# A change to a kernel

A Trainium2 kernel in raw Bass. Each change is traced through the code before it is run; then its result is given, and at the end why.

## The inputs

From the reference program:

~~~python
D_MODEL = 1024
BATCH = 1
SEQ = 256
DEPTH = 1
HEAD_DIM = 64
A_HEADS = 8
B_HEADS = 8
IDX_HEADS = 8
IDX_DIM = 64
DILATED_PATTERNS = ((128, 1), (512, 4), (2048, 16))
TOPK_MAX = 256
D_A = A_HEADS * HEAD_DIM
D_B = B_HEADS * HEAD_DIM
D_FF = ((8 * D_MODEL + 767) // 768) * 256
ROPE_THETA = 10000.0
RMS_EPS = 1e-6
BLOCK = 128
ATTN_SCALE = HEAD_DIM ** -0.5
IDX_SCALE = (IDX_DIM ** -0.5) * (IDX_HEADS ** -0.5)
IN_SPLITS = (D_A, D_A, D_A, D_B, HEAD_DIM, HEAD_DIM, IDX_HEADS * IDX_DIM, IDX_DIM, IDX_HEADS, D_MODEL, D_MODEL)
IN_OFFSETS = tuple(int(o) for o in np.cumsum(IN_SPLITS)[:-1])
D_IN = int(sum(IN_SPLITS))
MIX_WIDTH = D_MODEL
N_HEADS = (MIX_WIDTH // 2) // HEAD_DIM
N_KV_HEADS = 2
ATTN_WIDTH = N_HEADS * HEAD_DIM
KV_WIDTH = N_KV_HEADS * HEAD_DIM
CONV_CH = MIX_WIDTH - ATTN_WIDTH
CONV_GROUPS = CONV_CH // HEAD_DIM
CONV_W = 31
IN_WIDTH = ATTN_WIDTH + 2 * KV_WIDTH + 2 * CONV_CH
Q_BLOCK = 128
GRID_W = 64
ROPE_AXIS_DIM = HEAD_DIM // 2
def setup_inputs(seed=0):
    out = dict(first_inputs(seed))
    for name, value in second_inputs(seed + 1).items():
        if name != "x":
            out[name + "_2"] = value
    return out
def setup_inputs(seed=0):
    import zlib
    import numpy as np
    out = dict(_drawn_inputs(seed))
    spreads = {}
    factors = {'norm1_g_2': 3.384,
     'q_norm_g_2': 8.0,
     'k_norm_g_2': 8.0,
     'conv_b_2': 15.24,
     'conv_ln_g_2': 13.416,
     'conv_ln_b_2': 24.819,
     'norm2_g_2': 10.3,
     'final_g_2': 8.218}
    for name, (base, spread) in spreads.items():
        noise = np.random.default_rng([zlib.crc32(name.encode()), seed]).standard_normal(out[name].shape)
        drawn = base * np.exp(spread * noise) if base else spread * noise
        out[name] = __import__('jax').numpy.asarray(drawn.astype(out[name].dtype))
    for name, factor in factors.items():
        out[name] = (out[name] * factor).astype(out[name].dtype)
    return out
~~~

## The kernel

This version passes the check below. Parts that the changes do not touch are left out, as marked.

~~~python
from contextlib import ExitStack
import numpy as np
import concourse.bass as bass
from concourse import mybir
F32 = mybir.dt.float32
F32R = mybir.dt.float32r
U32 = mybir.dt.uint32
ALU = mybir.AluOpType
ACT = mybir.ActivationFunctionType
AX_X = mybir.AxisListType.X
P = 128
T = 256
TT = T // P
D = 1024
KD = D // P
HD = 64
NH = 8
FF = 2816
KF = FF // P
TOPK = 64
TAPS = 31
PAD = (TAPS - 1) // 2
POOL_TAPS = 16
# ... lines 24 to 35 left out
NNORM = 6
# ... lines 37 to 44 left out
GRANULES = (["qi0", "qi1", "small", "qb0", "qb1", "qa0", "qa1", "ka0", "ka1", "va0", "va1"]
# ... lines 46 to 53 left out
def slot_source(n):
    name = GRANULES[n]
    kind, i = name[:-1], name[-1:]
    if kind not in WIDE:
        return None
    i, first = int(i), n - int(i)
# ... lines 60 to 76 left out
C_ID, C_COS, C_SIN, C_ACOS, C_ASIN = 0, 128, 256, 384, 512
# ... lines 78 to 110 left out
class Psum:
# ... lines 112 to 114 left out
        self.at, self.order, self.uses, self.turn = {}, [], [0] * 8, dict.fromkeys(self.POOLS, 0)
        self.started = 0
    def plan(self, pool, name, bank=None):
        if bank is None:
            bank = self.POOLS[pool][self.turn[pool] % len(self.POOLS[pool])]
            self.turn[pool] += 1
        self.at[name] = (bank, self.uses[bank])
        self.order.append(name)
        self.uses[bank] += 1
    def bank(self, name):
        return self.banks[self.at[name][0]]
    def start(self, pe, name, freed=None):
        assert self.order[self.started] == name, (self.order[self.started], name)
        self.started += 1
        b, n = self.at[name]
        if freed:
            pe.wait_ge(*freed)
        elif n:
            pe.wait_ge(self.emptied[b], n)
        return self.banks[b]
    def fill(self, ins, name):
        ins.then_inc(self.filled[self.at[name][0]], 1)
    def full(self, eng, name):
        b, n = self.at[name]
        eng.wait_ge(self.filled[b], n + 1)
        return self.banks[b]
    def empty(self, ins, name, uses=1):
        ins.then_inc(self.emptied[self.at[name][0]], uses)
    def copied(self, eng, name):
        b, n = self.at[name]
        eng.wait_ge(self.emptied[b], n + 1)
def units(kind):
    return [(kind, t, j) for t in range(TT) for j in range(NH // 2)]
def pair_of(j):
    h = 4 * (j // 2) + j % 2
    return (h, h + 2)
IDX_UNITS = [(0, (0, 2, 4, 6)), (0, (1, 3, 5, 7))] + [(1, pair_of(j)) for j in range(NH // 2)]
SCORED_AHEAD = (("A", 0), ("A", 1), ("B", 0), ("B", 1), ("G", 0), ("G", 1))
PAIRED = "ABG"
GATE_STEPS = {"A": (0, 2, 4, 6, 8), "B": (1, 4, 8), "G": ()}
def gate_beside(kind, s):
    if s in GATE_STEPS[kind]:
        return GATE_STEPS[kind].index(s) + (len(GATE_STEPS["A"]) if kind == "B" else 0)
    return None
def scored_at(kind, s):
    if kind in PAIRED:
# ... lines 161 to 163 left out
    return [u for u in steps if u < len(units(kind)) and (kind, u) not in SCORED_AHEAD]
# ... lines 165 to 168 left out
    pieces = [(t, half) for half in range(2) for t in range(TT)]
    return sorted(pieces) if i == 2 else pieces
def nkeys(kind, t):
# ... lines 172 to 177 stand in the diff
    return ("match", h, t) if h < 2 else ("match", h)
def plan_psum(ps):
    def norm(i, banks=None):
# ... lines 181 to 183 left out
    def attention(kind):
        for s in range(len(units(kind)) + 2):
            for u in scored_at(kind, s):
                ps.plan("S", ("scores",) + units(kind)[u])
            if gate_beside(kind, s) is not None:
                ps.plan("D", ("gate", gate_beside(kind, s)))
            if (kind, s) == ("A", 0):
                for u in range(2):
# ... lines 192 to 211 stand in the diff
            ps.plan("D", (block, t))
    for t in range(TT):
        ps.plan("T", ("turn", "qi", t))
    ps.plan("T", ("turn", "k"))
    for t in range(TT):
        ps.plan("D", ("qa", t))
    for t in range(TT):
        ps.plan("T", ("turn", "qb", t))
    for n in range(2):
        ps.plan("S", ("index", n))
    for t in range(TT):
        ps.plan("D", ("ka", t))
    for n in range(2, 4):
        ps.plan("S", ("index", n))
    for t in range(TT):
        ps.plan("T", ("turn", "qa", t))
    for n in range(4, 6):
        ps.plan("S", ("index", n))
    for t in range(TT):
        ps.plan("D", ("va", t))
    for t in range(TT):
        ps.plan("T", ("turn", "ka", t))
    attention("A")
    attention("B")
# ... lines 236 to 243 left out
    for i, chunk in enumerate(chunks):
        ps.plan(None, chunk, bank=FF_BANKS[i % len(FF_BANKS)])
# ... lines 246 to 261 left out
    ps.plan("T", ("turn", "k2"))
    ps.plan("T", ("turn", "q2", 0))
    ps.plan("T", ("turn", "q2", 1))
    for u in range(2):
        ps.plan("S", ("scores",) + units("G")[u])
    attention("G")
    ps.plan(None, ("out2", 0, 0), bank=0)
    ps.plan(None, ("out2", 0, 1), bank=2)
# ... lines 270 to 276 stand in the diff
    ps.plan(None, ("norm", 3, 1, 0), bank=5)
    ps.plan(None, ("query", 1, 0), bank=2)
    ps.plan(None, ("norm", 3, 1, 1), bank=0)
# ... lines 280 to 283 left out
    ps.turn["D"] = 0
# ... lines 285 to 291 left out
def kernel_body(nc, x_in, stream, consts_in, params_in, norm_final, norm2_g, final_g,
                           peer_u, peer_v, out):
    with ExitStack() as ctx:
        def sb(name, shape, dt=F32):
            return ctx.enter_context(nc.sbuf_tensor(name, shape, dt))
        def sem(name):
            return ctx.enter_context(nc.semaphore(name))
        slab = sb("slab", [P, SLAB])
        base = slab_base(nc, slab)
        def at(name, col, shape, dt=F32):
            assert col + int(np.prod(shape[1:])) <= SLAB, name
            return nc.alloc_sbuf_tensor_at(name, shape, dt, offset=base + 4 * col)
# ... lines 304 to 336 left out
        w0 = x0 + 10 * D
        halves_of_late = {3: (w0 + D, w0 + 3 * D), 4: (x0 + 3 * D, w0 + 6 * D + 512)}
        half_query = {h: [at(f"raw_late{h}_{i}", col, [P, GRAIN // 2]) for i, col in enumerate(cols)] for h, cols in halves_of_late.items()}
        query_w = {h: raw[(NSPLIT + h) % RING] for h in range(RING)}
        query_w |= {5 + i: at(f"raw_late{5 + i}", col, [P, GRAIN]) for i, col in enumerate(late_cols)}
# ... lines 342 to 348 left out
        u_rows = [at(f"u_row{i}", col, [P, D]) for i, col in enumerate(u_cols)]
        v_rows = [at(f"v_row{i}", col, [P, D]) for i, col in enumerate(v_cols)]
        assert RING == 3 and len(set(u_cols + v_cols)) == 4 * BATCHES
        assert r0 + 2048 + 128 + 256 <= x0
        X = at("residual", x0, [P, TT, D])
# ... lines 354 to 359 left out
        yT_hi = at("yT_hi", x0 + 8 * D, [P, KD, T], F32R)
        hT_whole = at("hT_whole", x0 + 4 * D, [P, KD, T])
# ... lines 362 to 380 stand in the diff
        gain2 = sb("gain2", [P, D])
        tmp = gain2[:, :].rearrange("p (b n) -> p b n", b=2)
# ... lines 383 to 385 left out
        var = sb("var", [P, 2 * NNORM])
# ... lines 387 to 394 left out
        rden = sb("rden", [P, 3, TT, NH])
# ... lines 396 to 399 left out
        c0 = w0 + 5 * D + 2 * NKEY
# ... lines 401 to 420 left out
        def table(at, t, n=HD):
# ... lines 422 to 425 left out
        for b in range(6):
            banks.append(ctx.enter_context(nc.psum_tensor(f"bank{b}", [P, 512], F32)))
        hn_tile = ctx.enter_context(nc.psum_tensor("bank6_7", [P, 1024], F32))
        banks += [hn_tile[:, 0:512], hn_tile[:, 512:1024]]
        y_bank = banks[7]
        ps = Psum(banks, filled, emptied)
# ... lines 432 to 450 left out
        rotated_done = sem("rotated_done")
        relu_used = sem("relu_used")
# ... lines 453 to 459 stand in the diff
        high_done = sem("high_done")
        split_done = sem("split_done")
# ... lines 462 to 525 left out
        def _(sp):
            def load(n):
                r, source = n % RING, slot_source(n)
                if source is None:
                    sp.dma_start(raw[r][:, :], stream[n]).then_inc(weight_in[r], 16)
                    return
                first, half = source
                sp.dma_start(raw[r][:, :].rearrange("p (g n) -> p g n", g=2),
                             stream[first:first + 2, :, half * D:(half + 1) * D].rearrange("g p n -> p g n")).then_inc(weight_in[r], 16)
            sp.dma_start(X[:, 0, :], x_in[0:P, :]).then_inc(x_in_done[0], 16)
            sp.dma_start(consts[:, 0:P], consts_in[:, 0:P]).then_inc(ident_done, 16)
            sp.dma_start(X[:, 1, :], x_in[P:2 * P, :]).then_inc(x_in_done[1], 16)
            load(0)
            sp.dma_start(params[:, :], params_in).then_inc(consts_done, 16)
            load(1)
            sp.dma_start(consts[:, P:], consts_in[:, P:]).then_inc(tables_done, 16)
            load(2)
            def load_query(h):
                if h in half_query:
                    for half, home in enumerate(half_query[h]):
                        sp.dma_start(home[:, :], stream[NSPLIT + h, :, half * GRAIN // 2:(half + 1) * GRAIN // 2]).then_inc(late_weight_in[h - RING], 16)
                    return
                sp.dma_start(query_w[h][:, :], stream[NSPLIT + h]).then_inc(
                    weight_in[(NSPLIT + h) % RING] if h < RING else late_weight_in[h - RING], 16)
            for n in range(RING, NSPLIT):
                sp.wait_ge(split_done, n - RING + 1)
                load(n)
                if GRANULES[n] == "wp2":
                    ps.full(sp, ("conv", 3))
                    load_query(5)
                    load_query(4)
            for h in range(RING):
# ... lines 558 to 564 stand in the diff
                load_query(h)
            sp.wait_ge(last_in, 16)
            for half in range(2):
                cols = slice(half * 512, (half + 1) * 512)
                sp.wait_ge(fout_done, half + 1)
                sp.dma_start(out[0:P, cols], X[:, 0, cols]).then_inc(out_done, 16)
            for half in (1, 0):
                cols = slice(half * 512, (half + 1) * 512)
                sp.wait_ge(tile1_out if half == 0 else fout_done, 1 if half == 0 else 3)
                sp.dma_start(out[P:2 * P, cols], X[:, 1, cols]).then_inc(out_done, 16)
            sp.wait_ge(out_done, 2 * 16 * TT)
        @block.tensor
        def _(pe):
            mm = nc.tensor.matmul
            parts_read = [0]
            def mm3(out_ap, left, right, first, last, resumed=False):
                mm(out_ap, left[0], right[0], start=first, stop=False, skip_group_check=resumed)
                mm(out_ap, left[0], right[1], start=False, stop=False, skip_group_check=resumed)
                return mm(out_ap, left[1], right[0], start=False, stop=last, skip_group_check=resumed)
# ... lines 584 to 698 left out
            def pair_of_ff(name, j, fresh=None):
                w = granule(f"{name}{j}", KD)
                for chunks in halves_of(fresh):
                    for c in range(2):
                        bank = ps.start(pe, (name, j, c)) if chunks[0] == 0 else ps.bank((name, j, c))
                        for k in chunks:
                            high, low = cut(w, everything, k, slice(c * P, c * P + P))
                            mm(bank[:, :].rearrange("p (s t) -> p s t", s=2), high, hT_both[:, :, k, :], start=k == 0, stop=False,
                               skip_group_check=True)
# ... lines 708 to 710 left out
            def turn(source, name, n):
                bank = ps.start(pe, name)
                for c in range(n):
                    ins = nc.tensor.transpose(bank[:, c * P:(c + 1) * P], source(c), ident)
                ps.fill(ins, name)
# ... lines 716 to 729 left out
            def index_unit(n):
                t, heads = IDX_UNITS[n]
                nk = (t + 1) * P
                bank = ps.start(pe, ("index", n))
                for i, h in enumerate(heads):
                    rows = slice(HD * (h % 2), HD * (h % 2) + HD)
                    ins = mm(bank[:, i * nk:(i + 1) * nk], qT["qi"][rows, h // 2, t * P:(t + 1) * P],
                             kT[rows, 0, 0:nk], start=True, stop=True)
                ps.fill(ins, ("index", n))
            for t in range(TT):
                ps.copied(pe, ("turn", "qi", t))
            ps.copied(pe, ("turn", "k"))
            def index_pair(first):
                for n in range(first, first + 2):
# ... lines 744 to 750 left out
            def scores(kind, index, queries, key_of, s):
                _, t, j = units(kind)[s]
                nk = nkeys(kind, t) * P
                if kind == "G" and j == 0:
                    ps.copied(pe, ("turn", "q2", t))
                freed = (exp_done, 8 * index + s - 1) if kind == "G" and s >= 2 else None
                bank = ps.start(pe, ("scores",) + units(kind)[s], freed=freed)
                for i, h in enumerate(pair_of(j)):
                    rows = slice(HD * (h % 2), HD * (h % 2) + HD)
# ... lines 760 to 766 stand in the diff
                        scores(kind, index, queries, key_of, u)
                    f = gate_beside(kind, s)
                    if f is not None:
                        pair(f"gate{f}", ("gate", f), between=first_scores if s == 0 else None)
                    if kind == "G" and s == 8:
                        mean_of_conv(1)
                    if 1 <= s < 9:
                        _, t, j = todo[s - 1]
                        nb = nkeys(kind, t)
                        pe.wait_ge(exp_done, 8 * index + s)
# ... lines 777 to 806 stand in the diff
                    pe.wait_ge(conv_done, 1)
                else:
                    pe.wait_ge(parts_added, 1)
                    ps.copied(pe, ("taps",))
                for c in range(2 * half, 2 * half + 2):
                    ins = mm(ps.bank(("mean",))[:, 0:T], mean_w, conv_a[:, c, :], start=c == 0, stop=c == CC - 1)
                if half == 1:
                    ps.fill(ins, ("mean",))
            def var_of_conv(t):
                bank = ps.start(pe, ("var", t))
                pe.wait_ge(square_done, t + 1)
                for c in range(CC):
                    ins = mm(bank[:, 0:P], mean_w, conv_b[:, c, t * P:(t + 1) * P], start=c == 0, stop=c == CC - 1)
                ps.fill(ins, ("var", t))
            def taps(steps):
                for i in steps:
                    if i == 0:
                        pe.wait_ge(tap_diag_done, 1)
                        ps.copied(pe, ("conv", 3))
                        ps.start(pe, ("taps",))
                    ins = mm(ps.bank(("taps",))[:, 0:T], tap_diag[i], conv_in[:, 3, TAPS - PE_TAPS + i:TAPS - PE_TAPS + i + T],
# ... lines 828 to 836 stand in the diff
                    for t in range(TT):
                        ps.copied(pe, ("turn", name, t))
                for t in range(TT):
                    ps.copied(pe, ("va", t))
                for t in range(TT):
                    ps.copied(pe, ("turn", "qb", t))
                for u in range(2):
                    scores("A", 0, qT["qa"], keys_of_a, u)
            def first_scores_of_b():
# ... lines 846 to 852 stand in the diff
                bank = ps.start(pe, ("up", c))
                for i in range(2):
                    if c == 0:
                        for t in range(TT):
                            ps.copied(pe, ("y", "AB"[i], t))
                    part = [x[:, 4 * i:4 * i + 4, :] for x in w]
                    ins = channels(bank, i, part, (c % 2) * P, yT, range(4 * i, 4 * i + 4), 4 * i)
                ps.fill(ins, ("up", c))
            def merged_half(half):
                for c in range(4 * half, 4 * half + 4):
                    ps.copied(pe, ("up", c))
# ... lines 864 to 870 left out
            def down_part(j, t, half):
                w = parts_of(f"dn{j}", 2)
                bank = ps.start(pe, ("down", t, half)) if j == 0 else ps.bank(("down", t, half))
                for i in range(2):
                    k = 2 * j + i
                    ins = mm3(bank[:, :], cut((ff_hi, ff_lo), everything, k, slice(t * P, (t + 1) * P)),
                              cut(w, everything, i, slice(half * 512, (half + 1) * 512)), k == 0, k == KF - 1)
# ... lines 878 to 881 left out
            last = KF // 2 - 1
# ... lines 883 to 942 left out
            def out_products(q, t, *parts):
                n, first, last = GRANULES.index(f"wp{q}"), q // 2 == 0, q // 2 == 1
# ... lines 945 to 990 left out
            def query_of_head(h):
                w = query_weights(h)
                bank = ps.start(pe, ("query", h))
                for c in range(2):
                    for k in range(KD):
                        ins = mm(bank[:, c * T:(c + 1) * T], w(k, slice(c * P, (c + 1) * P)), hT_whole[:, k, :], start=k == 0, stop=k == KD - 1)
                ps.fill(ins, ("query", h))
            def score_tile(bank, h, t, at):
                for i in range(2):
                    ins = mm(bank[:, at + i * NKEY:at + (i + 1) * NKEY], query[:, h % 2, i, t * P:(t + 1) * P], keysT[:, i, :],
                             start=True, stop=True)
                return ins
            def tile_scores(h, t, freed=None):
                ps.copied(pe, ("query", h, t))
                ps.fill(score_tile(ps.start(pe, ("match", h, t), freed=freed), h, t, 0), ("match", h, t))
            def head_scores(h):
                ps.copied(pe, ("query", h))
# ... lines 1008 to 1010 left out
                ps.fill(ins, ("match", h))
            ps.copied(pe, ("y", "G", 0))
# ... lines 1013 to 1019 left out
            ps.fill(out_products(2, 0, "low tokens"), ("out2", 0, 0))
            high_tokens(3, 0)
# ... lines 1022 to 1028 stand in the diff
                ps.start(pe, ("out2", 1, q))
                done = high_tokens(q, 1)
                if q == 1:
                    done.then_inc(low_read, 1)
            ps.copied(pe, ("y", "G", 1))
# ... lines 1034 to 1036 left out
            for q in (2, 3):
# ... lines 1038 to 1040 left out
                ps.fill(out_products(q, 1, "low tokens"), ("out2", 1, q % 2))
# ... lines 1042 to 1095 left out
        def _(act):
# ... lines 1097 to 1112 left out
            def root_of_sums(n):
                activation(column(root, n), sumsq[:, 1, n:n + 1], ACT.Sqrt, scale=1.0 / D,
                           bias=column(var, n)).then_inc(root_done, 1)
# ... lines 1116 to 1134 left out
            def both_sums():
                warm(ACT.Sqrt)
                for t, half in halves_in_order("down"):
                    first, second = TT * 2 + t, TT * 3 + t
# ... lines 1139 to 1151 left out
                    if half == 0:
                        settle(activation(column(var, second), sumsq[:, 0, second:second + 1], ACT.Identity, scale=1.0 / D,
                                          bias=column(var, second)))
                    else:
                        root_of_sums(second)
                        root_of_sums(first)
            prepared = [0]
            def prepare(name, ahead=RING - 1):
                while prepared[0] <= min(GRANULES.index(name) + ahead, NSPLIT - 1):
                    n = prepared[0]
                    act.wait_ge(weight_in[n % RING], 16 * (n // RING + 1))
                    if parts_slot(n) == RING:
                        ps.full(act, ("taps",))
                        ps.full(act, ("scores",) + units("G")[-1])
                    elif n >= RING:
                        was_read(act, n - RING)
                    activation(w_hi[parts_slot(n)][:, :], raw[n % RING][:, :], ACT.Copy).then_inc(high_done, 1)
                    prepared[0] += 1
            def high_of_norm(i, halves=range(2)):
                for piece, (t, half) in enumerate(norm_pieces(i)):
                    if half not in halves or (i, t) == (2, 0):
                        continue
                    if i == 2 and (t, half) == (1, 0):
                        prepare("conv1", 0)
                    act.wait_ge(ht_full, 4 * i + piece + 1)
# ... lines 1177 to 1183 stand in the diff
                bank = ps.full(act, name)
                ps.empty(activation(out_ap, bank[:, :].rearrange("p (c t) -> p c t", c=4), ACT.Copy, scale=scale), name)
            def index_relu(n):
# ... lines 1187 to 1189 left out
                ps.empty(activation(relu[:, n % 2, :], bank[:, :], ACT.Relu), ("index", n))
            def attention(kind, index, base):
                todo = units(kind)
                for s in range(len(todo) + 1):
                    if s < len(todo):
                        _, t, j = todo[s]
                        nk = nkeys(kind, t) * P
                        act.wait_ge(max_done, 8 * index + s + 1)
                        if s >= 2:
                            ps.full(act, ("probs",) + todo[s - 2])
                        for i, h in enumerate(pair_of(j)):
                            source = ps.bank(("scores",) + todo[s]) if kind == "G" else S_sb[:, s % 2, :]
                            ins = activation(E_sb[:, s % 2, i * nk:(i + 1) * nk], source[:, i * nk:(i + 1) * nk], ACT.Exp,
                                             bias=negmax[:, index, t, h:h + 1],
                                             accum_out=den[:, index, t, h:h + 1])
# ... lines 1205 to 1215 stand in the diff
                    if f is not None:
                        prepare(f"gate{f}")
                        bank = ps.full(act, ("gate", f))
                        ps.empty(activation(gates[:, 2 * f:2 * f + 2, :], bank[:, :].rearrange("p (c t) -> p c t", c=2),
                                            ACT.Copy), ("gate", f))
                    if s >= 1:
# ... lines 1222 to 1236 stand in the diff
                        act.wait_ge(center_done, 1)
                    else:
                        ps.copied(act, ("mean",))
                    mine = slice(t * P, (t + 1) * P)
                    activation(conv_b[:, :, mine], conv_a[:, :, mine], ACT.Square).then_inc(square_done, 1)
            def sigmoid_of_gates(half):
                for f in (4, 5) if half == 0 else (6, 7):
                    ps.copied(act, ("gate", f))
# ... lines 1245 to 1251 left out
            for t in range(TT):
                copy_turned(("turn", "qi", t), qT["qi"][:, :, t * P:(t + 1) * P])
            name = ("turn", "k")
            ps.empty(activation(kT[:, :, :].rearrange("p w t -> p (w t)"), ps.full(act, name)[:, :], ACT.Copy), name)
            prepare("qa1")
            for t in range(TT):
                copy_turned(("turn", "qb", t), qT["qb"][:, :, t * P:(t + 1) * P])
# ... lines 1259 to 1278 left out
            for c in range(KD):
                act.wait_ge(merged_sum, c + 1)
                activation(merged_hi[:, c, :], ps.bank(("up", c))[:, 0:T], ACT.Copy).then_inc(merged_high, 1)
# ... lines 1282 to 1285 left out
            for t in range(TT):
                act.wait_ge(normed, 2 * TT + 3 * t + 1)
                activation(xs[:, t, 512:1024], X[:, t, 512:1024], ACT.Copy, scale=column(rstd, TT + t)).then_inc(normed_on_act, 1)
# ... lines 1289 to 1291 left out
            def high_of_ff(j):
                act.wait_ge(ff_full, j + 1)
                activation(ff_hi[:, 2 * j:2 * j + 2, :], full[:, j % 4, :].rearrange("p (c t) -> p c t", c=2),
                           ACT.Copy).then_inc(ff_high, 1)
# ... lines 1296 to 1311 left out
            def head_roots(n):
# ... lines 1313 to 1318 left out
                if n == 0:
                    act.wait_ge(final_rstd, 1)
                    activation(X[:, 0, :], hn[:, 0, :], ACT.Copy, scale=column(rstd, TT * 2)).then_inc(x_scaled, 1)
# ... lines 1322 to 1331 left out
            activation(X[:, 1, :], hn[:, 1, :], ACT.Copy, scale=column(rstd, TT * 2 + 1)).then_inc(x_scaled, 1)
# ... lines 1333 to 1340 left out
            name = ("turn", "k2")
            ps.empty(activation(kT[:, :, :].rearrange("p w t -> p (w t)"), ps.full(act, name)[:, :], ACT.Copy), name)
            for t in range(TT):
                copy_turned(("turn", "q2", t), qT["q2"][:, :, t * P:(t + 1) * P], SCALE)
# ... lines 1345 to 1347 left out
            attention("G", 2, 0)
            for t in range(TT):
                mine = slice(t * P, (t + 1) * P)
                ps.copied(act, ("var", t))
                activation(rstd_c[:, 1, mine], rstd_c[:, 0, mine], ACT.Sqrt).then_inc(lroot_done, 1)
            warm(ACT.Silu)
            for t in range(TT):
                mine = slice(t * P, (t + 1) * P)
                act.wait_ge(lnorm_done, t + 1)
                for c in range(CC):
                    ins = activation(conv_b[:, c, mine], conv_a[:, c, mine], ACT.Silu,
                                     bias=params[:, G_CONV + 2 * CC + c:G_CONV + 2 * CC + c + 1],
# ... lines 1360 to 1365 stand in the diff
                for half in range(2):
                    ps.copied(act, ("out2", t, half))
# ... lines 1368 to 1371 left out
            def copy_query_tile(h, t):
                bank = ps.full(act, ("query", h, t))
                ps.empty(activation(query[:, h, :, t * P:(t + 1) * P], bank[:, 0:2 * P].rearrange("p (w t) -> p w t", w=2), ACT.Copy),
                         ("query", h, t))
            def copy_match_tile(h, t):
                bank = ps.full(act, ("match", h, t))
                act.wait_ge(rstd_done, t + 1)
                activation(match[:, t * NH + h, :], bank[:, 0:2 * NKEY], ACT.Copy, scale=column(rstd, TT * 4 + t)).then_inc(match_done, 1)
            def copy_query(h):
                bank = ps.full(act, ("query", h))
                ps.full(act, ("match", h - 2) if h > 3 else ("match", h - 2, 1))
                ps.empty(activation(query[:, h % 2, :, :], bank[:, :].rearrange("p (w t) -> p w t", w=2), ACT.Copy), ("query", h))
            def copy_match(h):
                bank = ps.full(act, ("match", h))
                for t in range(TT):
                    ins = activation(match[:, t * NH + h, :], bank[:, t * 2 * NKEY:(t + 1) * 2 * NKEY], ACT.Copy,
                                     scale=column(rstd, TT * 4 + t))
                ins.then_inc(match_done, 1 if h < NH - 1 else 1 + TT * NH)
            def expert_exp_and_gelu(g, b, first=False):
                act.wait_ge(experts_ready, g + 1)
                activation(c_exp[:, b, :], c_top[:, b, :], ACT.Exp, bias=c_neg[:, b, :], scale=column(rstd, TT * 4) if first else 1.0,
# ... lines 1393 to 1415 left out
            for h in range(2, NH):
# ... lines 1417 to 1422 left out
                if h == 2:
                    act.wait_ge(gain2_done, 16)
                    activation(hn[:, 1, :], gain3, ACT.Copy).then_inc(gain_kept, 1)
# ... lines 1426 to 1451 left out
            activation(X[:, 1, 0:512], hn[:, 1, 0:512], ACT.Copy, scale=column(rstd, TT * 5 + 1)).then_inc(tile1_out, 1)
        @block.vector
        def _(dve):
# ... lines 1455 to 1474 left out
            def each(ap, n, width):
                return ap.unsqueeze(2).broadcast_to([P, n, width])
# ... lines 1477 to 1491 left out
            def gain_of_norm(i, half, t):
# ... lines 1493 to 1495 left out
                v.tensor_tensor(turned, turned, each(params[:, at:at + 4], 4, P), ALU.mult).then_inc(ht_full, 1)
# ... lines 1497 to 1553 left out
            def index_sum(n):
                t, heads = IDX_UNITS[n]
# ... lines 1556 to 1587 left out
            left = {c: list(range(first, TAPS - away)) for c, first, away in
# ... lines 1589 to 1611 left out
            def attention(kind, index, bias):
                todo = units(kind)
                for s in range(len(todo)):
# ... lines 1615 to 1622 stand in the diff
                        v.tensor_reduce(pair, bank[:, 0:2 * nk].rearrange("p (h n) -> p h n", h=2), AX_X, ALU.max,
                                        negate=True).then_inc(max_done, 1)
                    else:
# ... lines 1626 to 1630 left out
                        ps.empty(v.scalar_tensor_tensor(scaled, bank[:, 0:2 * nk].rearrange("p (h n) -> p h n", h=2), SCALE,
                                                        row(bias(t)[:, 0:nk], 2, nk), ALU.mult, ALU.add), name)
                        ps.copied(dve, name)
                        v.tensor_reduce(pair, scaled, AX_X, ALU.max, negate=True).then_inc(max_done, 1)
                    if kind == "A":
                        for _ in range(TOPK // 8 // (NH // 2)):
# ... lines 1637 to 1639 left out
                    if kind == "G":
                        if s == 7:
                            score_bank_read(todo[6])
                        conv_taps(6)
                        if s == 7:
                            conv_end()
# ... lines 1646 to 1658 stand in the diff
            def score_bank_read(unit):
                _, t, j = unit
                name = ("scores",) + unit
                dve.wait_ge(exp_done, 8 * 2 + 4 * t + j + 1)
                ps.empty(v.memset(flag[:, :], 0.0), name, NH // 2)
                ps.copied(dve, name)
            def conv_end():
# ... lines 1666 to 1670 left out
                ps.empty(v.tensor_tensor(conv_a[:, 3, :], conv_a[:, 3, :], bank[:, 0:T], ALU.add), ("taps",))
            def center_conv():
                bank = ps.full(dve, ("mean",))
                for t in range(TT):
                    mine = slice(t * P, (t + 1) * P)
# ... lines 1676 to 1678 left out
                    else:
                        ps.empty(ins, ("mean",))
            def low_of_y(kind, index, t):
                base = 4 if kind == "B" else 0
                where = (slice(None), slice(base, base + 4), slice(t * P, (t + 1) * P))
# ... lines 1684 to 1698 stand in the diff
                dve.wait_ge(merged_high, c + 1)
                ps.empty(v.tensor_tensor(merged_lo[:, c, :], ps.bank(("up", c))[:, 0:T], merged_hi[:, c, :].bitcast(F32),
                                         ALU.subtract), ("up", c))
# ... lines 1702 to 1749 left out
            for t in range(TT):
                for w in range(2):
# ... lines 1752 to 1754 left out
                    last = v.tensor_tensor(four(turn_tab[:, t, 2 * w + 1, :]), four(table(C_ASIN, t)),
# ... lines 1756 to 1767 left out
            def down_part(t, half):
                residual("down", parts=[(t, half)],
                         then=lambda t, cols: v.tensor_tensor(hn[:, t, cols], X[:, t, cols], gain2[:, cols], ALU.mult).then_inc(gained, 1))
# ... lines 1771 to 1848 left out
            attention("G", 2, None)
            for t in range(TT):
                bank = ps.full(dve, ("var", t))
                ps.empty(v.tensor_scalar(rstd_c[:, 0, t * P:(t + 1) * P], bank[:, 0:P], EPS, None, ALU.add), ("var", t))
            def layer_norm(t):
                mine = slice(t * P, (t + 1) * P)
                dve.wait_ge(lroot_done, t + 1)
                settle(v.reciprocal(rstd_c[:, 0, mine], rstd_c[:, 1, mine]))
                if t:
                    ps.copied(dve, ("mean",))
                v.tensor_tensor(conv_a[:, :, mine], conv_a[:, :, mine], row(rstd_c[:, 0, mine], CC, P), ALU.mult).then_inc(lnorm_done, 1)
            def low_of_conv(t):
                mine = slice(t * P, (t + 1) * P)
                dve.wait_ge(conv_high, t + 1)
# ... lines 1863 to 1871 stand in the diff
                at = G_NORM + 8 * 3 + 4 * half
                ps.empty(v.tensor_tensor(hT_whole[:, 4 * half:4 * half + 4, t * P:(t + 1) * P],
                                         bank[:, :].rearrange("p (c t) -> p c t", c=4), each(params[:, at:at + 4], 4, P), ALU.mult), name)
# ... lines 1875 to 1883 left out
            first_scores = ps.bank(("match", 0, 0))
            lists = [(first_scores[:, w * NKEY:(w + 1) * NKEY], s_top[:, w, :], s_work[:, 1, w, :], s_idx[:, 0, w, :]) for w in range(2)]
# ... lines 1886 to 2127 left out
        def _(pool):
# ... lines 2129 to 2143 left out
            before = GRANULES.index("wp0") + 1
# ... lines 2145 to 2155 left out
            for tap in range(TAPS - POOL_TAPS, TAPS):
                first = tap == TAPS - POOL_TAPS
# ... lines 2158 to 2171 left out
            def gather(table_in, rows, arrived, b, m, last=None, pair=(0, 1)):
                named = expert if table_in is peer_u else expert_v
                for i in pair:
                    nc.gpsimd.indirect_dma_start(
                        rows[2 * m + i][:, :], None, table_in,
                        bass.IndirectOffsetOnAxis(ap=named[:, b, 2 * m + i:2 * m + i + 1], axis=0)).then_inc(arrived[m] if i == 0 or last is None else last, 16)
# ... lines 2178 to 2258 left out
def kernel(**inputs):
# ... lines 2260 to 2264 left out
    qa, ka, va, qb, kb, vb, qi, ki, wi, ga, gb = [w_in[:, ofs[i]:ofs[i + 1]] for i in range(11)]
# ... lines 2266 to 2285 left out
    cols = lambda x: x.reshape(-1, P).T
# ... lines 2287 to 2305 left out
~~~

## The check

Each version is built for the chip and then run in the instruction-level simulator with its race detector on. The run must end, and the outputs must be finite and agree with the reference within bounds. A version can fail by a data race, a semaphore race, a deadlock, NaN or inf, wrong values, a read of memory that it has not written, or a refusal by the build. The simulator fills memory that was never written with NaN and refuses most reads of bytes that still belong to an earlier tile. The race detector takes semaphore waits and drains, with what follows from them, as order. Queue order serves between TensorE's matmuls and transposes, except in the row-tile case below; on another engine it does not order a compute instruction's write after an earlier compute instruction's read, whatever the distance. It also counts as data races, when nothing orders them, two engines on one PSUM bank and 32-partition quadrant, reads included; two matmuls from different row tiles of one tiling mode into one bank and quadrant; and two Pool instructions in which different Q7 cores both read or both write the same 16 partitions, the cores being counted from each operand's start partition. A wait on an engine's compute instruction covers its earlier compute instructions. Most reads of SBUF or PSUM bytes last written under another tensor's name are refused, padding included.

## Change 1, to the kernel above

~~~diff
--- before.py
+++ after.py
@@ -172,6 +172,8 @@
     return TT if kind == "G" else t + 1
 def scored_after(h):
     return [h - 1] + ([h] if h == NH - 1 else [])
+VALUES_AT = {3: 0, 5: 2, 8: 4, 9: 6}
+FACTOR_AT = {6: 0, 9: 1}
 def turned_back(h, t=None):
     return ("query", h, t) if h < 2 else ("query", h)
 def scores_of(h, t=None):
@@ -192,20 +194,20 @@
                     ps.plan("S", ("scores",) + units(kind)[u])
             if 1 <= s < 9:
                 ps.plan("T", ("probs",) + units(kind)[s - 1])
-            if s == 7:
-                ps.plan("T", ("y", kind, 0))
+            if s in FACTOR_AT:
+                ps.plan("T", ("factor", kind, FACTOR_AT[s]))
+            if s in (3, 8):
+                ps.plan(None, ("y", kind, s // 8), bank=7)
             if kind == "G" and s == 0:
                 ps.plan(None, ("taps",), bank=1)
             if kind == "G" and s == 7:
                 ps.plan(None, ("mean",), bank=3)
-        if kind == "G":
-            for t in range(TT):
-                ps.plan(None, ("var", t), bank=3 + t)
-        else:
-            if kind == "A":
-                for u in range(2):
-                    ps.plan("S", ("scores",) + units("B")[u])
-            ps.plan("T", ("y", kind, 1))
+            if kind == "G" and s == 8:
+                for t in range(TT):
+                    ps.plan(None, ("var", t), bank=3 + t)
+        if kind == "A":
+            for u in range(2):
+                ps.plan("S", ("scores",) + units("B")[u])
     norm(0)
     for block in ("qi", "small", "qb"):
         for t in range(TT):
@@ -270,7 +272,6 @@
     ps.plan(None, ("norm", 3, 0, 0), bank=5)
     ps.plan(None, ("query", 0, 0), bank=0)
     ps.plan(None, ("norm", 3, 0, 1), bank=3)
-    ps.plan(None, ("y", "G", 1), bank=6)
     ps.plan(None, ("match", 0, 0), bank=3)
     ps.plan(None, ("out2", 1, 1), bank=4)
     ps.plan(None, ("out2", 1, 0), bank=1)
@@ -362,19 +363,20 @@
         hn = at("hn", x0 + 8 * D, [P, TT, D])
         S_sb = at("S_sb", w0, [P, 2, 512])
         E_sb = at("E_sb", w0 + D, [P, 2, 512])
-        PT = at("PT", w0 + 2 * D, [P, 2, 512])
+        PT = at("PT", w0 + 2 * D, [P, 4, 512])
         merged_lo = at("merged_lo", w0, [P, KD, T], F32R)
         relu = at("relu", w0 + 3 * D, [P, 2, 512])
         score = at("score", w0 + 4 * D, [P, TT, T])
         selected = at("selected", w0 + 4 * D + 512, [P, TT, T])
         conv_p = at("conv_p", w0 + 4 * D, [P, T])
         conv_m = at("conv_m", w0 + 4 * D + T, [P, T])
-        y_tok = at("y_tok", w0 + 5 * D, [P, 512])
+        rden_wide = at("rden_wide", w0 + 5 * D, [P, NH, HD])
         ff_lo = at("ff_lo", w0, [P, KF, T], F32R)
         match = at("match", w0, [P, TT * NH + 1, 2 * NKEY])
         query = at("query", w0 + 4 * D + 2 * NKEY, [P, 2, 2, T])
         assert w0 + 5 * D + 512 + 2 * D <= SLAB
         full = at("full", w0 + 5 * D + 512, [P, 4, 512])
+        rden_rows = full[:, 1, :]
         hot = full[:, 0, :].rearrange("p (w a b) -> p w a b", w=2, b=ETOP)
         consts = sb("consts", [P, NCONST])
         params = sb("params", [P, NPARAM])
@@ -453,7 +455,8 @@
         max_done = sem("max_done")
         exp_done = sem("exp_done")
         pv_done = sem("pv_done")
-        y_emptied = sem("y_emptied")
+        factor_done = sem("softmax_factors_done")
+        y_scaled = sem("y_scaled")
         gate_done = sem("gate_done")
         part_read = sem("part_read")
         low_read = sem("low_out_weights_read")
@@ -558,7 +561,7 @@
                 sp.wait_ge(split_done, NSPLIT + h - RING + 1)
                 load_query(h)
                 if h == 0:
-                    ps.full(sp, ("probs",) + units("G")[-1])
+                    ps.full(sp, ("y", "G", 1))
                     load_query(3)
             sp.wait_ge(conv_out, 2)
             for h in (6, 7):
@@ -760,7 +763,7 @@
                     ins = mm(bank[:, i * nk:(i + 1) * nk], queries[rows, h // 2, t * P:(t + 1) * P],
                              key_of(h)[rows, 0:nk], start=True, stop=True)
                 ps.fill(ins, ("scores",) + units(kind)[s])
-            def attention(kind, index, queries, key_of, value_of, in_front_of_last_turn=None, first_scores=None):
+            def attention(kind, index, queries, key_of, value_of, then=None, first_scores=None):
                 todo = units(kind)
                 for s in range(len(todo) + 2):
                     for u in scored_at(kind, s):
@@ -777,30 +780,40 @@
                         turn(lambda c: E_sb[:, (s - 1) % 2, c * P:(c + 1) * P], ("probs",) + todo[s - 1], 2 * nb)
                     if kind == "G" and s == 7:
                         taps(range(sum(TAPS_AT[:s]), PE_TAPS))
-                    if s == 7:
-                        turn_y(kind, index, 0)
                     if kind == "G" and s == 9:
                         for t in range(TT):
                             var_of_conv(t)
-                    if s >= 2:
-                        _, t, j = todo[s - 2]
-                        nb = nkeys(kind, t)
-                        ps.copied(pe, ("probs",) + todo[s - 2])
-                        if j == 0 and 2 * index + t:
-                            pe.wait_ge(y_emptied, 2 * index + t)
-                        for i, h in enumerate(pair_of(j)):
-                            for kb in range(nb):
-                                ins = mm(y_bank[:, h * HD:(h + 1) * HD], PT[:, (s - 2) % 2, (i * nb + kb) * P:(i * nb + kb + 1) * P],
-                                         value_of(kb, h), start=kb == 0, stop=kb == nb - 1)
-                        ins.then_inc(pv_done, 1)
+                    if s in FACTOR_AT:
+                        turn_factors(kind, index, FACTOR_AT[s])
+                    if s in VALUES_AT:
+                        weighted_values(kind, VALUES_AT[s], value_of)
                     if kind == "G" and s < len(TAPS_AT) - 1:
                         taps(range(sum(TAPS_AT[:s]), sum(TAPS_AT[:s + 1])))
                     if kind == "G" and s == 7:
                         mean_of_conv(0)
-                if kind != "G":
-                    if in_front_of_last_turn:
-                        in_front_of_last_turn()
-                    turn_y(kind, index, 1)
+                if then:
+                    then()
+            def weighted_values(kind, first, value_of):
+                _, t, j = units(kind)[first]
+                nb = nkeys(kind, t)
+                bank = ps.bank(("y", kind, t)) if j else ps.start(pe, ("y", kind, t))
+                for u in (first, first + 1):
+                    ps.copied(pe, ("probs",) + units(kind)[u])
+                for heads in ((0,), (1,)) if kind == "A" else ((0, 1),):
+                    cols = slice((j + heads[0]) * P, (j + heads[-1] + 1) * P)
+                    for kb in range(nb):
+                        for odd in range(2):
+                            probs = PT[:, (first + odd) % 4, 0:2 * nb * P].rearrange("p (i b n) -> p i b n", i=2, b=nb)
+                            ins = mm(bank[odd * HD:(odd + 1) * HD, cols].rearrange("p (i n) -> p i n", i=len(heads)),
+                                     value_of(kb, pair_of(j + odd)[heads[0]]), probs[:, heads[0]:heads[-1] + 1, kb, :],
+                                     start=kb == 0, stop=kb == nb - 1, skip_group_check=True)
+                if j:
+                    ps.fill(ins, ("y", kind, t))
+                else:
+                    ins.then_inc(pv_done, 1)
+            def turn_factors(kind, index, t):
+                pe.wait_ge(factor_done, 2 * index + t + 1)
+                turn(lambda c: rden_wide[:, 2 * c:2 * c + 2, :].rearrange("p h n -> p (h n)"), ("factor", kind, t), 4)
             def mean_of_conv(half):
                 if half == 0:
                     ps.start(pe, ("mean",))
@@ -828,9 +841,6 @@
                              start=i == 0, stop=i == PE_TAPS - 1)
                     if i == PE_TAPS - 1:
                         ps.fill(ins, ("taps",))
-            def turn_y(kind, index, t):
-                pe.wait_ge(y_emptied, 2 * index + t + 1)
-                turn(lambda c: y_tok[:, c * P:(c + 1) * P], ("y", kind, t), 4)
             keys_of_a = lambda h: qT["ka"][:, h // 2, :]
             def first_scores_of_a():
                 for name in ("qa", "ka"):
@@ -846,7 +856,7 @@
                 for u in range(2):
                     scores("B", 1, qT["qb"], lambda h: kT[:, 1, :], u)
             attention("A", 0, qT["qa"], keys_of_a, lambda kb, h: va[:, kb, h * HD:(h + 1) * HD], first_scores=first_scores_of_a,
-                      in_front_of_last_turn=first_scores_of_b)
+                      then=first_scores_of_b)
             attention("B", 1, qT["qb"], lambda h: kT[:, 1, :], lambda kb, h: vb[:, kb, :])
             for c in range(KD):
                 w = granule(f"up{c // 2}", KD)
@@ -1022,7 +1032,6 @@
             turn_of_out(0, 0)
             ps.fill(out_products(3, 0, "low tokens"), ("out2", 0, 1))
             query_of_tile(0, 0, fresh=True, between=lambda: turn_of_out(0, 1))
-            turn_y("G", 2, 1)
             tile_scores(0, 0)
             pe.wait_ge(y_high, 2 * 2 + 2)
             for q in (1, 0):
@@ -1177,7 +1186,8 @@
                     activation(hT_hi[:, 4 * half:4 * half + 4, t * P:(t + 1) * P],
                                ps.bank(("norm", i, t, half))[:, :].rearrange("p (c t) -> p c t", c=4), ACT.Copy).then_inc(ht_high, 1)
             def high_of_y(kind, base, t):
-                bank = ps.full(act, ("y", kind, t))
+                bank = ps.bank(("y", kind, t))
+                act.wait_ge(y_scaled, 2 * "ABG".index(kind) + t + 1)
                 activation(yT_hi[:, base:base + 4, t * P:(t + 1) * P], bank[:, :].rearrange("p (c t) -> p c t", c=4),
                            ACT.Copy).then_inc(y_high, 1)
             def copy_turned(name, out_ap, scale=1.0):
@@ -1205,11 +1215,11 @@
                         ins.then_inc(exp_done, 1)
                     if (kind, s) == ("B", 0):
                         high_of_y("A", 0, 1)
+                    if s == 7:
+                        high_of_y(kind, base, 0)
                     if s == 8:
                         if kind == "G":
                             warm(ACT.Sqrt)
-                        high_of_y(kind, base, 0)
-                        if kind == "G":
                             prepare("wp3", 0)
                             squares_of_conv()
                     f = gate_beside(kind, s)
@@ -1222,15 +1232,30 @@
                         name = ("probs",) + todo[s - 1]
                         n = 2 * nkeys(kind, todo[s - 1][1]) * P
                         bank = ps.full(act, name)
-                        if s >= 3:
-                            act.wait_ge(pv_done, 8 * index + s - 2)
-                        ps.empty(activation(PT[:, (s - 1) % 2, 0:n], bank[:, 0:n], ACT.Copy), name)
+                        if index or s > 4:
+                            probs_used(8 * index + s - 1 - 4)
+                        ps.empty(activation(PT[:, (s - 1) % 4, 0:n], bank[:, 0:n], ACT.Copy), name)
+                    if s == 6 or (s == 8 and kind != "G"):
+                        copy_factor(kind, s // 8)
                     if kind == "G" and s in (1, 2):
                         prepare(f"wp{s}", 0)
                 if kind == "B":
                     prepare("gate7", RING)
                 if kind == "B":
                     high_of_y(kind, base, 1)
+            def probs_used(unit):
+                kind, t, last = "ABG"[unit // 8], unit // 4 % 2, unit // 2 % 2
+                if last:
+                    ps.full(act, ("y", kind, t))
+                else:
+                    act.wait_ge(pv_done, 2 * (unit // 8) + t + 1)
+            def copy_factor(kind, t):
+                name = ("factor", kind, t)
+                bank = ps.full(act, name)
+                before = 2 * "ABG".index(kind) + t
+                if before:
+                    act.wait_ge(y_scaled, before)
+                ps.empty(activation(rden_rows, bank[:, :], ACT.Copy), name)
             def squares_of_conv():
                 for t in range(TT):
                     if t == 0:
@@ -1360,6 +1385,8 @@
                                      scale=params[:, G_CONV + CC + c:G_CONV + CC + c + 1])
                 settle(ins)
                 activation(yT_hi[:, CC:2 * CC, mine], conv_b[:, :, mine], ACT.Copy).then_inc(conv_high, 1)
+                if t == 0:
+                    copy_factor("G", 1)
             act.dma_start(gain3, norm2_g).then_inc(gain2_done, 16)
             def sums_of_tile(t):
                 n = TT * 4 + t
@@ -1615,8 +1642,8 @@
                     _, t, j = todo[s]
                     nk = nkeys(kind, t) * P
                     name = ("scores",) + todo[s]
-                    if s == 6 and kind != "A":
-                        normalise(kind, index, 0)
+                    if s == 5:
+                        factors_of(kind, index, 0)
                     bank = ps.full(dve, name)
                     pair = negmax[:, index, t, pair_of(j)[0]:pair_of(j)[1] + 1:2]
                     if kind == "G":
@@ -1646,13 +1673,14 @@
                             score_bank_read(todo[7])
                     if (kind, s) == ("B", 0):
                         low_of_y("A", 0, 1)
-                    if s == 6 and kind == "A":
+                    if s == 6:
                         normalise(kind, index, 0)
                     if s == 7:
                         low_of_y(kind, index, 0)
                 if kind == "G":
                     center_conv()
-                else:
+                factors_of(kind, index, 1)
+                if kind != "G":
                     normalise(kind, index, 1)
                     if kind == "B":
                         low_of_y(kind, index, 1)
@@ -1684,15 +1712,14 @@
                 dve.wait_ge(y_high, 2 * index + t + 1)
                 ps.empty(v.tensor_tensor(yT_lo[where], ps.bank(("y", kind, t))[:, :].rearrange("p (c t) -> p c t", c=4),
                                          yT_hi[where].bitcast(F32), ALU.subtract), ("y", kind, t))
-            def normalise(kind, index, t):
+            def factors_of(kind, index, t):
                 dve.wait_ge(exp_done, 8 * index + 4 * t + 4)
                 settle(v.reciprocal(rden[:, index, t, :], den[:, index, t, :]))
-                dve.wait_ge(pv_done, 8 * index + 4 * t + 4)
-                if index or t:
-                    before = ("y", kind, 0) if t else ("y", "ABG"[index - 1], 1)
-                    ps.full(dve, before)
-                v.tensor_tensor(y_tok[:, :].rearrange("p (h n) -> p h n", h=NH), y_bank[:, :].rearrange("p (h n) -> p h n", h=NH),
-                                each(rden[:, index, t, :], NH, HD), ALU.mult).then_inc(y_emptied, 1)
+                v.tensor_copy(rden_wide[:, :, :], each(rden[:, index, t, :], NH, HD)).then_inc(factor_done, 1)
+            def normalise(kind, index, t):
+                ps.copied(dve, ("factor", kind, t))
+                y = ps.full(dve, ("y", kind, t))
+                v.tensor_tensor(y[:, :], y[:, :], rden_rows, ALU.mult).then_inc(y_scaled, 1)
             attention("A", 0, lambda t: table(C_LOGC, t, T))
             attention("B", 1, lambda t: selected[:, t, :])
             def low_of_merged(c):
@@ -1863,9 +1890,9 @@
                 v.tensor_tensor(yT_lo[:, CC:2 * CC, mine], conv_b[:, :, mine], yT_hi[:, CC:2 * CC, mine].bitcast(F32),
                                 ALU.subtract).then_inc(conv_out, 1)
             layer_norm(0)
-            normalise("G", 2, 1)
             layer_norm(1)
             low_of_conv(0)
+            normalise("G", 2, 1)
             def turned_gain(t, half):
                 name = ("norm", 3, t, half)
                 bank = ps.full(dve, name)
~~~

### Trace

1. The diff, in order.
 - VALUES_AT {3:0, 5:2, 8:4, 9:6} and FACTOR_AT {6:0, 9:1} are new tables.
 - plan_psum: ("factor", kind, t) joins pool T at s=6 and s=9; ("y", kind, 0/1) moves to bank 7 at s=3 and s=8; the "var" plans move to s=8; ("y","G",1) on bank 6 goes.
 - PT grows from 2 to 4 slots; y_tok becomes rden_wide [P,8,64]; rden_rows is full[:,1,:].
 - Semaphore y_emptied goes; factor_done and y_scaled come.
 - SP waits on ("y","G",1) before load_query(3).
 - PE: weighted_values and turn_factors replace the value products and turn_y.
 - ACT: high_of_y waits on y_scaled; PT writes use probs_used; copy_factor is new.
 - DVE: factors_of and a new normalise.

2. Space. PT spans w0+2048 to w0+4096 columns (4*512 = 2048), where D=1024. Before, it ended at w0+3072. Relu starts at w0+3D = w0+3072 and has [2,512], ending at w0+4096. So PT slots 2 and 3 lie on relu. Score at w0+4D is untouched. rden_wide has 512 columns, as y_tok had, at w0+5D to w0+5D+512; full starts there. No SBUF growth follows.

3. Relu against PT. Is relu still read when PT slot 2 is written? Relu is written by ACT in index_relu and read by index_sum, whose lines are partly left out. PT slot 2 of "A" is written at s=3 after probs unit 2. The attention scores of A use score bank turns, and DVE's A attention follows index_sum in its own order. ACT waits max_done 8*0+s+1 at s=0, which DVE increments after its index sums if those precede attention("A"); the printed order places index_sum before attention. A wait on an engine's compute instruction covers its earlier compute instructions, so relu reads on DVE are ordered. If Pool reads relu, the line is unseen. The name question: are PT bytes written under PT before read? The PT slots are written whole per unit over 0:n, and weighted_values reads 0:2*nb*P, the same n. This closes.

4. A loop, kind A, by hand. Steps run 0 to 9; units are t=0 j=0..3 (0..3) and t=1 j=0..3 (4..7). At step s PE turns unit s-1 (s in 1..8) and at 3 takes units 0,1; at 5 units 2,3; at 8 units 4,5; at 9 units 6,7. ACT copies unit s-1 into slot (s-1)%4 at its step s. Unit 4 is copied at s=5 with probs_used(8*0+5-1-4=0): kind A, t=0, last=0//2%2=0, so pv_done>=1. That is raised by weighted_values at s=3. Unit 6 (s=7): unit 2, last=1, ps.full(y A 0), from s=5. For B, s=1: unit 8+1-1-4=4: t=1, last=0, pv_done>=2, raised at A's s=8. s=3: unit 6, full(y,A,1), from A's s=9. For G, s=1: unit 12: pv_done>=4. The counts hold: one per (kind,t).

5. Slots. weighted_values(first) reads slots first%4 and (first+1)%4 for units first, first+1. Units 4,5 use slots 0,1. Writing unit 5 into slot 1 waits on probs_used(1): pv_done>=1. Both units 0,1 are read by then. This closes.

6. Operand shapes. out is bank[odd*64:(odd+1)*64, cols] viewed (i n). j is the unit's pair index, 0 or 2. cols for heads (0,1): j*128 to (j+2)*128, 256 columns; moving probs[:, 0:2, kb, :] is [128,2,128]. lhsT is value [128,64], giving 64 output partitions. pair_of(0)=(0,2), pair_of(1)=(1,3), pair_of(2)=(4,6), pair_of(3)=(5,7). Row half odd, column block c=j+i: head for odd=0,j=0,i=0 is 0 and i=1 is 2; odd=1 is 1, 3. Block c holds heads 2c and 2c+1: c=0 gives 0,1; c=1 gives 2,3; c=2 gives 4,5; c=3 gives 6,7. That is the order turned y had. For A, heads split and value_of(kb, pair_of(j+odd)[heads[0]]) picks each; for B and G the pair shares one value. B's vb is head-independent; for G with two KV heads, pair (0,2) and (1,3) lie in the first group of four, (4,6),(5,7) in the second. This closes.

7. has_written in bank 7. Start at kb=0 clears bits of the whole bank on the quadrants written. Odd 0 is quadrants 0,1 and odd 1 is 2,3, so groups interleaved by odd do not clear each other. Within one quadrant, groups run one after another: A's head 0 finishes its kb loop before head 1 starts. The bits cleared for finished columns do not alter data. The two column tiles share one row tile (K=128), so the same-bank rule for row tiles is not met. Values stay.

8. Layout of the factor. rden_wide is [P tokens, 8, 64]; transposing columns c*128.. gives row = (h%2)*64+n, column = token, for heads 2c, 2c+1. y's block c has the same rows. rden_rows multiplies matching elements. rden order is by h, as den is. This closes.

9. Normalise: y read and written in place in bank 7, with rden_rows in SBUF; one PSUM tensor input, legal, fp32 4-byte output. full(y) fills once per y. It waits copied(factor). ACT reads y after y_scaled, index 2*kind+t+1: order A0,A1,B0,B1,G0,G1, each +1.

10. Bank 7 turnover. y A 0 started at s=3, emptied by low_of_y("A",0,0) at DVE s=7. y A 1 starts at PE s=8, waits emptied. DVE s=7 low_of_y needs y_high 1, by ACT at s=7 (high_of_y in its loop after exp of unit 7, before its later probs copy at s=7). Does ACT's exp 7 need DVE max 8, which comes before low_of_y in DVE's s=7? Yes; then ACT does high_of_y waiting on y_scaled 1, from DVE s=6 normalise, which waits factor copy at ACT s=6. ACT s=6's copy_factor waits the factor turn at PE s=6, waiting factor_done 1 from DVE s=5, which waits exp_done 4. No cycle: PE s=6 turn of factor also needs only a T bank freed.

11. Pool T order. Plan per step: probs s-1, then factor. PE: turn probs, then at s=6 turn_factors. At s=9: factor only, and y plan at s=8 precedes. At s=8 the plan has y then var for G, PE starts y at s=8 in VALUES_AT. The var plans at s=8 come after y; PE runs var_of_conv at s=9 before turn_factors and weighted_values. Order at s=9 for PE: var, factor. Plan: s=8 var, s=9 factor. Same. mean planned at s=7: PE mean_of_conv(0) starts it at the end of s=7; plan order at s=7 probs, mean. Taps s=0 unchanged. For s=3: plan probs, y, and PE turns probs then starts y. Agreement in order.

12. A's end: PE s=9 turn_factors waits factor_done 2 from DVE after its loop, exp_done 8. Then weighted_values(6). Then first_scores_of_b. ACT's copy_factor(A,1) is at s=8: waits factor filled, PE s=9. DVE factors_of(A,1) after the loop, whose low_of_y(A,0,0) precedes; PE s=8 waits that for y A 1. ACT's s=8 copies probs 7 before copy_factor, so PE s=9's copied probs are met. copy_factor waits y_scaled 1. No cycle. high_of_y(A,1) is ACT B step 0; DVE normalise(A,1) before it; low_of_y(A,1) at DVE B s=0, y B 0 at PE s=3. Closes.

13. rden_wide reuse: factors_of(A,1) overwrites rden_wide after PE's transposes for t=0. DVE observed copied(factor A 0) in normalise at s=6, which follows PE's transpose. For B,0 DVE waited normalise(A,1). For G,1 DVE factors_of follows normalise(G,0) at s=6. rden_rows overwrite by ACT waits y_scaled. These close.

14. full[:,1,:] under rden_rows. Full's FF users follow B; G's after the FF. Later, hot uses full[:,0,:], another slot. c0 = w0+5D+2*NKEY begins columns near rden_wide and full for the expert phase; these are lines left out. With NKEY=128 (query at 2*NKEY=256 fits a 512-column bank of 2*NKEY*2 tiles), c0 = w0+5D+256, past query's end at w0+4D+256+1024 = w0+5D+256. Query itself starts at w0+4D+256, so it overlaps rden_wide's first 256 columns. copy_query_tile(0,0) on ACT writes there, after copy_factor("G",1), which waits the transposes. Match spans w0 to w0+17*256 = w0+4352, over PT; writes follow PE's reads since match scores come later on PE. Ordered.

15. G tail. ACT's copy_factor("G",1) sits after conv_high t=0 and before t=1's Silu, which waits lnorm_done 2; DVE does layer_norm(0), layer_norm(1), low_of_conv(0), then normalise("G",2,1), which waits copied(factor G 1). low_of_conv(0) needs conv_high 1, raised before copy_factor. layer_norm(1) waits lroot_done 2, done earlier. No cycle. Factor G 1 is filled at PE s=9 after var; PE var_of_conv waits square_done from ACT s=8 squares_of_conv, which waits center_done and mean from DVE center_conv, before factors_of. Mean half 1 at PE s=8 waits parts_added and taps. PE s=8 weighted_values(4) starts y G 1, waiting low_of_y(G,0) at DVE s=7, in turn ACT s=7. DVE s=7 score_bank_read waits exp_done 23. All forward.

16. Var at bank 3+t = 3, 4, and mean on 3. Plan order mean then var keeps uses. Scores G freed by score_bank_read. T-pool banks of factor G 1 are emptied by ACT, and later users there wait on emptied counts. Does ("y","G",1) on bank 7 meet ("norm",...)/hn_tile use? Later G-side bank-7 users would count emptied via low_of_y(G,1), whose call lies in left-out lines or follows y_high 6 on PE. SP's wait on full(y,G,1) covers PT reads for raw_late3 at w0+D and w0+3D: w0+3D is now PT slots 2,3, hence the moved wait. E_sb at w0+D is read by the probs turns, earlier on PE. raw_late6/7 and late_cols homes for head 4 at w0+6D+512 = full[:,2..]: full starts w0+5D+512, slot 1 at w0+6D to w0+6D+512. So head 4's half begins exactly after rden_rows. raw_late5, 6, 7 columns are left out.

17. Weighing. Every printed count and order closes. The riskiest access is the late query loads over PT and rden_rows; ps.full(sp, ("y","G",1)) and the w0+6D+512 boundary close it. What remains is the left-out homes and PSUM users. The forecast is a pass.

Verdict before the run: it passes the check (chance of passing: 77 in 100).

### Result

The version passed the check. It also gave the right result on a Trainium2 chip.

## Why change 1 passed

A near version failed with a data race:

~~~text
RaceCondition: Single-core race (core 0)
WRITE(full_139) without proper synchronization with prior op WRITE(raw_late4_1_82) that updates late_weight_in4 to 32, but this WRITE only waited on late_weight_in4 >= 0. The prior op is SDMA packets on HWDGE queue of SP (qSPDynamicHW) engines 0,1,2,3,4,5,6,7,8,9,10,11,12,13,14,15 (#77 on engine 0).
Prior Instruction I-294 :  SP DMACopy out=[dt.float32@raw_late4_1_82_set:[[1024, 128], [1, 1024]]] in=[dt.float32@stream_dram_set+19661824:[[2048, 128], [1, 1024]]] queue=qSPDynamicHW mode=Copy oob_is_err=True cce_op=AluOpType.bypass single_packet=False ant_dge_precooked=True  update:S[late_weight_in4]+=16
[cut]
~~~

From that version to this one:

~~~diff
--- before.py
+++ after.py
@@ -377,5 +377,5 @@
         assert w0 + 5 * D + 512 + 2 * D <= SLAB
         full = at("full", w0 + 5 * D + 512, [P, 4, 512])
-        rden_rows = full[:, 3, :]
+        rden_rows = full[:, 1, :]
         hot = full[:, 0, :].rearrange("p (w a b) -> p w a b", w=2, b=ETOP)
         consts = sb("consts", [P, NCONST])
@@ -562,5 +562,5 @@
                 load_query(h)
                 if h == 0:
-                    ps.full(sp, ("probs",) + units("G")[-1])
+                    ps.full(sp, ("y", "G", 1))
                     load_query(3)
             sp.wait_ge(conv_out, 2)
~~~

The delicate place is the home of `rden_rows`. `full` starts at `w0 + 5 * D + 512` and has four 512-column slots: slot 1 is w0+6D to w0+6D+512, slot 3 is w0+7D to w0+7D+512.

`halves_of_late` puts one half of head 4's query weights at `w0 + 6 * D + 512`. The message's `[1, 1024]` makes it run to w0+7D+512. `load_query(4)` is issued early, after the load of "wp2" and the wait on `("conv", 3)`, and so can land while G's factors are still being copied.

In the near version `rden_rows = full[:, 3, :]` lies inside that half. The message names a write under `full` against the write of `raw_late4_1` with no wait on `late_weight_in4`; the writer is likely `copy_factor`, since that instruction is cut off. With `full[:, 1, :]` the rows end exactly where the half begins. The rule comes from the message and the code's addresses.

The other hunk matters too. `load_query(3)` also fills w0+3D to w0+4D, now PT slots 2 and 3. Those are read by `weighted_values` for units 6 and 7, after the last probs turn. `ps.full(sp, ("y", "G", 1))` follows that read; the old wait likely did not cover it (this hunk alone: not run).

The trace in hindsight. Step 16 decided it: it found both the boundary at w0+6D+512 and the reason for the later SP wait. Its words "late_cols homes for head 4" are false: `late_cols` serves heads 5 and up, and head 4 comes from `halves_of_late`.

Step 14 is false in "copy_query_tile(0,0) on ACT writes there". Head 0 fills w0+4D+256 to w0+4D+768; the overlap with `rden_wide`, w0+5D to w0+5D+256, belongs to head 1's half.

Step 3 (index sums on DVE), the G values in step 6, NKEY and the expert columns in step 14, and the remaining late homes and bank-7 users in step 16 rested on left-out lines. The pass settles these for the simulator, and the right result on the chip was reported separately.

To carry over. When a buffer is placed in a slot of an aliased region, or grows over a neighbour, compute its column range against every early prefetch into that region, and check that each prefetch waits on the last reader and the last writer of the bytes.
